# A change to a kernel

A Trainium2 kernel in raw Bass. Each change is traced through the code before it is run; then its result is given, and at the end why.

## The inputs

From the reference program:

~~~python
D_MODEL = 1024
BATCH = 1
SEQ = 256
DEPTH = 1
GRID_W = 64
CTX_LEN = 256
NORM_EPS = 1e-6
N_MOD = 6
NA_HEADS = 16
NA_HEAD_DIM = 64
NA_WIDTH = NA_HEADS * NA_HEAD_DIM
NA_KH = 8
NA_KW = 16
ROPE_BASE = 10000.0
SSD_WIDTH = 2 * D_MODEL
SSD_HEAD_DIM = 64
SSD_HEADS = SSD_WIDTH // SSD_HEAD_DIM
SSD_GROUPS = 4
SSD_STATE = 128
SSD_CONV = 5
SSD_CHUNK = 128
SSD_XBC = SSD_WIDTH + 2 * SSD_GROUPS * SSD_STATE
N_EXPERTS = 16
EXPERT_FF = 2048
EC_CAPACITY_FACTOR = 2
IN_COLS = 3 * NA_WIDTH + SSD_WIDTH + SSD_XBC + 2 * SSD_HEADS + 2 * D_MODEL
DEPTH_2 = 2
HEAD_DIM = 64
A_HEADS = 4
A_VDIM = 2 * HEAD_DIM
B_HEADS = 8
B_BRANCHES = ((128, 1), (512, 4), (2048, 16))
B_BLOCK = 128
C_HEADS = 16
C_Q_RANK = 384
C_KV_RANK = 256
C_NOPE = 64
C_ROPE = 32
C_VDIM = 64
C_SCALE = (C_NOPE + C_ROPE) ** -0.5
IDX_HEADS = 8
IDX_DIM = 64
IDX_ROPE = 32
TOPK_MAX = 256
Q_BLOCK = 128
D_FF = 4 * D_MODEL
PLE_DIM = 256
ROPE_THETA = 10000.0
EPS = 1e-6
N_EVEN = (DEPTH_2 + 1) // 2
F32 = jnp.float32
def setup_inputs(seed=0):
    out = dict(first_inputs(seed))
    for name, value in second_inputs(seed + 1).items():
        if name != "x":
            out[name + "_2"] = value
    return out
def setup_inputs(seed=0):
    import zlib
    import numpy as np
    out = dict(_drawn_inputs(seed))
    spreads = {}
    factors = {'norm_post_ffn': 3.268,
     'na_rpb': 7.136,
     'ssd_d_skip': 4.442,
     'g_cq_2': 2.743,
     'g_ckv_2': 5.435}
    for name, (base, spread) in spreads.items():
        noise = np.random.default_rng([zlib.crc32(name.encode()), seed]).standard_normal(out[name].shape)
        drawn = base * np.exp(spread * noise) if base else spread * noise
        out[name] = jnp.asarray(drawn.astype(out[name].dtype))
    for name, factor in factors.items():
        out[name] = (out[name] * factor).astype(out[name].dtype)
    return out
~~~

## The kernel

This version passes the check below. Parts that the changes do not touch are left out, as marked.

~~~python
from contextlib import ExitStack
import numpy as np
import concourse.bass as bass
from concourse import mybir
F32 = mybir.dt.float32
F32R = mybir.dt.float32r
ALU = mybir.AluOpType
ACT = mybir.ActivationFunctionType
AX = mybir.AxisListType
P = 128
L = 256
TT = L // P
D = 1024
KT = D // P
# ... lines 15 to 19 left out
WORK = 29120
NA_HEADS, GRID_W, NA_KH, NA_KW = 16, 64, 8, 16
SSD_W, SSD_HEADS, SSD_G, SSD_N, CONV = 2048, 32, 4, 128, 5
GB = SSD_W // SSD_G // P
GH = SSD_HEADS // SSD_G
NE, FF, CAP = 16, 2048, 32
A_HEADS, B_HEADS = 4, 8
# ... lines 27 to 32 stand in the diff
ADA_FIRST, ADA_SET = 4, 4
LAM_INIT = 0.2
# ... lines 35 to 93 left out
def blocks(w, kt, n):
    k, c = w.shape
    return w.reshape(k // (kt * P), kt, P, c // n, n).transpose(0, 3, 2, 1, 4).reshape(k // (kt * P), c // n, P, kt * n)
def layouts(v):
# ... lines 98 to 109 left out
    pc = [col(a["b_ada"][0])] + [col(a["norm_" + n][0]) for n in ("pre_mix", "post_mix", "pre_ffn", "post_ffn")]
# ... lines 111 to 131 left out
    for n, c0, c1, kt, width in (("qk", 0, 2 * D, KT, 256), ("v", 2 * D, z0, 4, 512), ("z", z0, x0, KT, 256), ("x", x0, bc0, KT, 256),
                                 ("bc", bc0, dt0, KT, SSD_N), ("dt", dt0, dt0 + 2 * SSD_HEADS, KT, 2 * SSD_HEADS),
                                 ("g", dt0 + 2 * SSD_HEADS, w.shape[1], KT, 256)):
# ... lines 135 to 138 left out
    for n, kt in (("gate", 2), ("up", 2), ("down", 4)):
# ... lines 140 to 142 left out
    for n, kt, width in (("mlp_in", KT, 256), ("mlp_out", 4, 512), ("ple_proj", 2, D), ("ple_gate", KT, 512)):
        out["w_" + n] = np.stack([blocks(w, kt, width) for w in a["w_" + n + "_2"]])
    ab = a["w_in_ab_2"][0].reshape(D, 6, 512)
    out["w_ab_qk"] = blocks(ab[:, [0, 1, 3, 4]].reshape(D, 4 * 512), KT, 256)
# ... lines 147 to 153 stand in the diff
    odd = np.concatenate([CNOPE + rotated, CNOPE + (rotated ^ 16), plain])
# ... lines 155 to 161 stand in the diff
def build(nc, d, out):
    es = ExitStack()
    with es:
        def sb(name, shape, dt=F32):
            return es.enter_context(nc.sbuf_tensor(name, shape, dt))
        def sem(name):
            return es.enter_context(nc.semaphore(name))
# ... lines 169 to 173 left out
        work = sb("work", [P, WORK])
        def parts_in_work(name, shape, at):
            return nc.alloc_sbuf_tensor_at(name, shape, F32R, offset=work_at + 4 * at)
# ... lines 177 to 192 left out
        gain = sb("gain", [P, 2, KT])
# ... lines 194 to 197 left out
        bank = [es.enter_context(nc.psum_tensor(f"bank{i}", [P, 512], F32)) for i in range(8)]
# ... lines 199 to 204 left out
        def pc(name, i, n=1):
            return pcol[:, PCOL[name] + i:PCOL[name] + i + n]
# ... lines 207 to 211 left out
            def take(self, *dims):
                n = int(np.prod(dims))
                v = work[:, self.at:self.at + n]
                self.at += n
                assert self.at <= self.end, self.at
                if len(dims) == 1:
                    return v
                names = "abcde"[:len(dims)]
                return v.rearrange(f"p ({' '.join(names)}) -> p {' '.join(names)}", **dict(zip(names, dims)))
# ... lines 221 to 225 left out
        chunk_used = sem("chunk_used")
        stage_end = sem("stage_end")
        gemm_ready, gemm_freed = sem("gemm_ready"), sem("gemm_freed")
        rows_ready = sem("rows_ready")
        dve_step, act_step, pool_step = sem("dve_step"), sem("act_step"), sem("pool_step")
# ... lines 231 to 244 left out
        def stepper(eng, s):
            def link(ins):
                counts[id(s)] = counts.get(id(s), 0) + 1
                ins.then_inc(s, 1)
                eng.wait_ge(s, counts[id(s)])
            return link
# ... lines 251 to 260 left out
        GROUP, groups = {}, 0
# ... lines 262 to 270 left out
        SPLIT = []
        def chunk(name, src, kt, n, released=None, split=False):
            if released is None:
                used[0] += 1
                released = (chunk_used, used[0])
            CHUNK[name] = len(chunks)
            NAME_OF[len(chunks)] = name
            chunks.append((src, kt, n, released))
            if split:
                assert kt * n <= SLOT // 2
                SPLIT.append(name)
# ... lines 282 to 324 left out
        UPS, DOWNS = DFF // 256, DFF // 512
# ... lines 326 to 328 left out
        pp_ready, pp_taken = sem("pp_ready"), sem("pp_taken")
# ... lines 330 to 344 left out
        for i, n in enumerate(("aq", "ak", "av", "bq", "bk", "bv")):
            if n[1] == "v":
                token_chunks(n, d["w_ab_v"], i // 3, GROUP[n] + TT)
# ... lines 348 to 358 stand in the diff
        def slot(name):
            c = CHUNK[name]
            _, kt, n, _ = chunks[c]
            return ring[:, c % SLOTS, 0:kt * n].rearrange("p (t n) -> p t n", t=kt)
        hi_made, lo_made = sem("hi_made"), sem("lo_made")
        def halves_of(name, memory):
            c = CHUNK[name]
            _, kt, n, _ = chunks[c]
            return [memory[:, c % SLOTS, i * SLOT // 2:i * SLOT // 2 + kt * n] for i in range(2)]
        def split_upper(act, name):
            c = CHUNK[name]
            act.wait_ge(slot_full[c % SLOTS], slot_count(c))
            act.copy(halves_of(name, ring_parts)[1], halves_of(name, ring)[0]).then_inc(hi_made, 1)
        def split_lower(dve, name):
            lo, hi = halves_of(name, ring_parts)
            dve.wait_ge(hi_made, SPLIT.index(name) + 1)
            dve.tensor_tensor(lo, halves_of(name, ring)[0], hi, ALU.subtract).then_inc(lo_made, 1)
        PIECE = 512
        def split_lower_pool(pool, name):
            lo, hi = halves_of(name, ring_parts)
            whole = halves_of(name, ring)[0]
            _, kt, n, _ = chunks[CHUNK[name]]
            pool.wait_ge(hi_made, SPLIT.index(name) + 1)
            for c in range(0, kt * n, PIECE):
                ins = pool.tensor_tensor(lo[:, c:c + PIECE], whole[:, c:c + PIECE], hi[:, c:c + PIECE], ALU.subtract)
            ins.then_inc(lo_made, 1)
# ... lines 385 to 388 left out
        def split_chunk(pe, name):
            _, kt, n, _ = chunks[CHUNK[name]]
            pe.wait_ge(lo_made, SPLIT.index(name) + 1)
            lo, hi = (x.rearrange("p (t n) -> p t n", t=kt) for x in halves_of(name, ring_parts))
            return hi, lo
        def product3(pe, out, a, b, start, stop):
            pe.matmul(out, a[0], b[0], start=start, stop=False)
            pe.matmul(out, a[0], b[1], start=False, stop=False)
            return pe.matmul(out, a[1], b[0], start=False, stop=stop)
        def slot_count(c):
            return 16 * (c // SLOTS + 1)
        def wait_chunk(pe, name):
            c = CHUNK[name]
            pe.wait_ge(slot_full[c % SLOTS], slot_count(c))
        def feat_groups(pe, name, blocks, rows, t0, t1, first, n_groups, ready=None):
# ... lines 404 to 429 left out
        def feat_groups_whole(pe, name, blocks, act, t0, t1, first, n_groups):
            w = slot(name)
            wait_chunk(pe, name)
            kt = chunks[CHUNK[name]][1]
            for i in range(n_groups):
                n = first + i
                if n >= 4:
                    pe.wait_ge(gemm_freed, n - 3)
                for k in range(kt):
                    last = pe.matmul(bank[n % 4][:, 0:t1 - t0], w[:, k, (blocks + i) * P:(blocks + i + 1) * P],
                                     act[:, k, t0:t1], start=k == 0, stop=k == kt - 1)
                last.then_inc(gemm_ready, 1)
        def token_groups_whole(pe, name, act, tiles, width, first):
            w = slot(name)
            wait_chunk(pe, name)
            kt = chunks[CHUNK[name]][1]
            for i in tiles:
                n = first + i
                if n >= 4:
                    pe.wait_ge(gemm_freed, n - 3)
                for k in range(kt):
                    last = pe.matmul(bank[n % 4][:, 0:width], act[:, k, i * P:(i + 1) * P], w[:, k, 0:width],
                                     start=k == 0, stop=k == kt - 1)
                last.then_inc(gemm_ready, 1)
# ... lines 454 to 476 left out
                    last.then_inc(rows_ready, 1)
        MERGE, EXPERTS, ATTENTION, MLP, PLE, LATENT = range(6)
# ... lines 479 to 488 stand in the diff
                act.wait_ge(ready, n)
                square = act.activation(junk[h], src, ACT.Square, accum_out=small[:, c + h:c + h + 1])
                if squared is None:
# ... lines 492 to 497 left out
            act.activation(small[:, c + 3:c + 4], small[:, c + 1:c + 2], ACT.Sqrt, bias=small[:, c + 2:c + 3], scale=1.0 / D).then_inc(done, 1)
# ... lines 499 to 501 left out
        def norm_dve(dve, end, t):
# ... lines 503 to 505 left out
            dve.wait_ge(norm_std, 2 * NORMED.index(end) + t + 1)
# ... lines 507 to 520 left out
        def wait_turned(pe, end, n):
            pe.wait_ge(hn_made, 4 * (end - 1) + n)
        def turn_tile(pe, end, t):
            for j in range(2):
                if end in NORMED:
                    pe.wait_ge(norm_done, 4 * NORMED.index(end) + 2 * t + j + 1)
                    src = xnm[:, t, :]
                else:
                    pe.wait_ge(x_done, 4 * end + 2 * t + j + 1)
                    src = xres[:, t, :]
# ... lines 531 to 538 stand in the diff
                src = turn_bank(end, t, j)[:, :].rearrange("p (k q) -> p k q", k=4)
                if mul is None:
                    dve.tensor_copy(dst, src).then_inc(hn_made, 1)
                    continue
                m = mul[:, 4 * j:4 * j + 4].unsqueeze(2).broadcast_to([P, 4, P])
                if not parts:
                    dve.tensor_tensor(dst, src, m, ALU.mult).then_inc(hn_made, 1)
                    continue
# ... lines 547 to 553 stand in the diff
            root_of_rows(act, [(ready, counts_of[2 * t + h], bank[4 + 2 * t + h][:, :]) for h in range(2)],
                         [junk[:, 2 * t + h, :] for h in range(2)], 32 + 8 * t, post_std, post_squared, 4 * POSTED.index(end) + 2 * t)
# ... lines 556 to 570 left out
        def gained(dve, end, tmp, t, h):
            dve.wait_ge(post_squared, 4 * POSTED.index(end) + 2 * t + h + 1)
            dve.tensor_tensor(tmp[:, 2 * t + h, :], bank[4 + 2 * t + h][:, :], grow[:, 512 * h:512 * h + 512], ALU.mult).then_inc(post_gained, 1)
        def residual(dve, end, tmp, t):
            link = stepper(dve, dve_step)
            c = 36 + 8 * t
            dve.wait_ge(post_std, 2 * POSTED.index(end) + t + 1)
            link(dve.reciprocal(small[:, c:c + 1], small[:, c - 1:c]))
            dve.wait_ge(post_gained, 4 * POSTED.index(end) + 2 * t + 2)
            for h in range(2):
                x = x_halves[t][h]
                dve.scalar_tensor_tensor(x, tmp[:, 2 * t + h, :], small[:, c:c + 1], x, ALU.mult, ALU.add).then_inc(x_done, 1)
        def close_dve(dve, end, tmp, mul=None, parts=False, together=False):
# ... lines 584 to 645 left out
        def ada_act(act):
# ... lines 647 to 655 left out
            hi, whole = halves_of("q0_0", ring_parts)[1], halves_of("q0_0", ring)[0]
# ... lines 657 to 675 left out
        def ada_pool(pool):
            lo, hi = halves_of("q0_0", ring_parts)
            whole = halves_of("q0_0", ring)[0]
            pool.wait_ge(hi_made, 1)
            for c in range(1024, 2048, PIECE):
                ins = pool.tensor_tensor(lo[:, c:c + PIECE], whole[:, c:c + PIECE], hi[:, c:c + PIECE], ALU.subtract)
# ... lines 682 to 716 left out
        def ada_dve(dve):
# ... lines 718 to 730 left out
            lo, hi = halves_of("q0_0", ring_parts)
# ... lines 732 to 793 left out
        def rope_act(act, group, extra=None):
# ... lines 795 to 799 left out
            if extra is not None:
                dst, src = extra
# ... lines 802 to 811 left out
        def roped_groups(pe, name, rows, t1, swap, between, ready=None, extra={}):
# ... lines 813 to 821 left out
        def rope_dve(dve, cos, sin, outs):
# ... lines 823 to 831 left out
            for i, (dst, p0, p1) in enumerate(outs):
                ins = dve.tensor_tensor(dst, rp[p0:p1, 0, :], rp[p0:p1, 1, :], ALU.add)
# ... lines 834 to 880 left out
        def att_dve(dve, A, after, lam_of=None, between={}):
# ... lines 882 to 945 left out
        def head_values(A, v, PT, heads, causal, first, store, banks=(4, 5)):
# ... lines 947 to 1004 left out
        def first_queries(pe):
            x = [t[:, :, 0:L] for t in hT]
            def add(w, b, k, i, first=False, last=False):
                return pe.matmul(bank[b][:, 0:L], w[:, k, b % 2 * P:b % 2 * P + P], x[i][:, k, :], start=first, stop=last,
                                 skip_group_check=True)
# ... lines 1010 to 1262 left out
        cin = r3.take(2, 2, L + 4)
# ... lines 1264 to 1997 left out
        HALF = NE // 2
# ... lines 1999 to 2041 left out
        def route_dve(dve):
# ... lines 2043 to 2066 left out
            src = affT
            for r in range(CAP // 8):
                link(dve.max(top[0:NE, r, :], src[0:NE, :]))
                link(dve.match_replace(left[0:NE, :], top[0:NE, r, :], src[0:NE, :], -1.0))
                src = left
# ... lines 2072 to 2119 left out
        def expert_pe(pe, e, e2):
            first = type(e) is int and e == 0
            rows = xgT[:, HALF] if first else xg[:, e2]
# ... lines 2123 to 2197 left out
        def expert_dve(dve, e, e2, at):
            dve.wait_ge(scattered, 4 * e + 4)
            dve.tensor_scalar(xg[:, e2], xgT[:, bass.ds(e + at, 1)].rearrange("p e k c -> p (e k) c"), 1.0, None, ALU.mult).then_inc(xg_staged, 1)
# ... lines 2201 to 2221 left out
        def expert_dve_first(dve, e):
# ... lines 2223 to 2229 left out
            for half in range(2):
                p0 = 64 * half
                dve.tensor_scalar(pg[p0:p0 + 64, e, half, :], PgT[p0:p0 + 64, e, :], 1.0, None, ALU.mult).then_inc(pg_staged, 1)
            dve.wait_ge(gate_acted, e + 2)
# ... lines 2234 to 2245 stand in the diff
        gterm = rm.take(2, 512)
        PLE_AT = WORK - 2 * L - TT * D - 512
        rm = Region(PLE_AT)
        ppl = rm.take(TT, D)
# ... lines 2250 to 2266 left out
        def take_ple(act, l, i):
            t, h = i // 2, i % 2
# ... lines 2269 to 2275 stand in the diff
                    n = GROUP[f"up{l}"] + 2 * i + b
                    pe.wait_ge(gemm_freed, n - 3)
                    if 2 * i + b in (0, 3):
                        pe.wait_ge(pp_taken, 4 * l + (3 if i == 0 else 4))
# ... lines 2280 to 2287 stand in the diff
                w = split_chunk(pe, f"dn{l}{i}{h}")
                for k in range(4):
                    last = product3(pe, bank[4 + 2 * t + h][:, :], [x[:, 4 * i + k, t * P:(t + 1) * P] for x in hid], [x[:, k, :] for x in w],
# ... lines 2291 to 2302 stand in the diff
                        turn_tile(pe, MLP + 3 * l, 0)
                    last = part(DOWNS - 2, h, t)
                    if t == 1:
                        last.then_inc(chunk_used, 1)
                    part(DOWNS - 1, h, t).then_inc(rows_ready, 1)
        def units_of(l):
            return [f"up{l}{i}" for i in range(UPS)] + [f"dn{l}{i}{h}" for i, h in DOWN_ORDER]
        SPLIT_EARLY = 2
        def mlp_act(act, l):
# ... lines 2312 to 2327 stand in the diff
            round_hid(2 * UPS - 1)
            for u in units[UPS + SPLIT_EARLY + 1:]:
                split_upper(act, u)
            close_act(act, MLP + 3 * l, rows_ready, [ROWS[f"dn{l}"] + j + 1 for j in range(4)], tmpm)
        def mlp_dve(dve, l):
            units = units_of(l)
# ... lines 2334 to 2349 stand in the diff
                split_lower(dve, u)
            dve.wait_ge(grow_loaded, 16 * (2 * l + 2))
# ... lines 2352 to 2358 left out
        def ple_pe(pe, l):
            end = MLP + 3 * l
            for t in range(TT):
                if t == 1:
                    turn_tile(pe, end, 1)
                for h in range(2):
# ... lines 2365 to 2368 left out
                    for k in range(KT):
                        if h == 0 and k % 4 == 0:
                            wait_turned(pe, end, (2, 2, 3, 4)[2 * t + k // 4])
                        last = pe.matmul(bank[n % 4][:, :], hn[:, k, t * P:(t + 1) * P], wg[:, k, :], start=k == 0, stop=k == KT - 1)
                    last.then_inc(gemm_ready, 1)
                    if l == 0 and t == 1 and h == 0:
# ... lines 2375 to 2402 stand in the diff
            pool.dma_start(pT, d["pT"][l].rearrange("(k p) n -> p k n", p=P)).then_inc(pT_in, 16)
        r6 = Region(AFTER_N + KT * L, ROPE0)
# ... lines 2405 to 2413 left out
        lam_sub_sum, lam_sub_root, av_ready, av_stored, sub_done, sub_ready, sub_out = (sem(n) for n in (
# ... lines 2415 to 2430 left out
        def ab_proj_act(act):
            split_upper(act, "ak_0")
            for t in "ab":
# ... lines 2434 to 2438 left out
                for i in range(TT):
                    n = GROUP[t + "v"] + i
                    act.wait_ge(gemm_ready, n + 1)
                    act.copy(v_ab[t][:, i, :], bank[n % 4][:, :]).then_inc(gemm_freed, 1)
# ... lines 2443 to 2509 left out
        def ab_att_act(act):
# ... lines 2511 to 2515 left out
            act.activation(sub[:, 1, :], sub[:, 0, :], ACT.Sqrt, bias=epsc[:, :], scale=1.0 / P).then_inc(lam_sub_root, 1)
# ... lines 2517 to 2519 left out
        def ab_att_dve(dve):
# ... lines 2521 to 2528 left out
            dve.tensor_reduce(sub[:, 0, :], oA2, AX.X, ALU.add).then_inc(lam_sub_sum, 1)
# ... lines 2530 to 2534 left out
            def take_a(dve, r):
                dve.wait_ge(sub_ready, r + 1)
                for i in range(2):
                    dve.tensor_scalar(obT[:, 2 * r + i, :], bank[5][:, i * L:i * L + L], pc("sub", 0), None, ALU.mult).then_inc(sub_out, 1)
            att_dve(dve, AB, AB.hooks[1], between={3: scale_a, 8: lambda dve: take_a(dve, 0), 11: lambda dve: take_a(dve, 1)})
            dve.wait_ge(grow_loaded, 16)
            close_dve(dve, ATTENTION, tmp_o, pc("mlp_pre2", 0, 8), parts=True)
# ... lines 2542 to 2557 stand in the diff
        acc = r9.take(TT, L)
        bsel = r9.take(TT, L)
# ... lines 2560 to 2566 stand in the diff
        (c_std, c_norm, c_rot, ct_ready, ct_out, ix_ready, ix_relu, ix_added) = (sem(n) for n in (
             "c_std", "c_norm", "c_rot", "ct_ready", "ct_out", "ix_ready", "ix_relu", "ix_added"))
        AC = Attention(2 * C_HEADS, 1, lambda u: causal_w(unit(u)[1]), lambda u: bsel[:, unit(u)[1], 0:causal_w(unit(u)[1])], C_SCALE, lambda i: s_c[:, i % SOFT, :], pr_c,
                       lambda u: PT_c[:, head_of(u) % 3, 0:unit(u)[1] + 1, unit(u)[1] * P:unit(u)[1] * P + P], (3, 6))
        AC.together = 1
# ... lines 2572 to 2626 stand in the diff
            att_pe(pe, AC, scores, AC.hooks[0])
            pe.wait_ge(att_stored, (AC.values_first + C_HEADS) // 2)
            rows_product(pe, "o1", oTc, lambda pe: turn_tile(pe, LATENT, 0))
            ple_products(pe, 1, LATENT)
        def c_act(act):
            link = stepper(act, act_step)
            junk = acc.rearrange("p t l -> p (t l)")
            def latent_root(t, j):
                at, n = ((0, CQ), (CQ, CKV))[j]
                act.wait_ge(gemm_freed, GROUP["cin"] + (2, 2, 3, 4)[2 * t + j])
# ... lines 2637 to 2664 stand in the diff
                act.wait_ge(gemm_ready, n + 1)
                act.copy(v_c[:, t, 512 * h:512 * h + 512], bank[n % 4][:, :]).then_inc(gemm_freed, 1)
            for h in range(C_HEADS):
                n = GROUP["uq"] + h
                act.wait_ge(gemm_ready, n + 1)
                act.copy(q_c[:, h, :], bank[n % 4][:, 0:L]).then_inc(gemm_freed, 1)
            att_act(act, AC, AC.hooks[2])
# ... lines 2672 to 2677 stand in the diff
                pool.tensor_tensor(q_c[:, h, :], q_c[:, h, :], tb(("cq_even", "cq_odd")[h % 2]), ALU.mult).then_inc(q_rotated, 1)
        def c_dve(dve):
            link = stepper(dve, dve_step)
# ... lines 2681 to 2691 stand in the diff
                        if not odd:
                            link(ins)
                else:
                    ins = dve.tensor_copy(kiT, b[:, 0:L])
                ins.then_inc(ct_out, 1)
            r0 = CQ + CKV
            def rotate_keys(t):
# ... lines 2699 to 2709 left out
                dve.tensor_copy(kr[:, 2:4, :], cct[:, t, r0 + 64:r0 + 96].unsqueeze(1).broadcast_to([P, 2, 32])).then_inc(c_rot, 1)
            def normalise_latents(t, j):
                at, n = ((0, CQ), (CQ, CKV))[j]
# ... lines 2713 to 2715 left out
                x = cct[:, t, at:at + n]
                dve.tensor_scalar(x, x, stc[:, 8 + i:9 + i], None, ALU.mult).then_inc(c_norm, 1)
            dve.wait_ge(gemm_freed, GROUP["cin"] + 2)
# ... lines 2719 to 2724 stand in the diff
            dve.wait_ge(gemm_freed, GROUP["cin"] + 4)
            normalise_latents(1, 1)
            rotate_keys(1)
            link(dve.tensor_scalar(wi, cct[:, :, CW - IDX_HEADS:CW], IDX_HEADS ** -0.5 * HD ** -0.5, None, ALU.mult))
# ... lines 2729 to 2736 stand in the diff
                    dve.wait_ge(gemm_freed, g)
                dve.tensor_tensor(qi[:, h, :], bank[g % 4][:, 0:L], tb("ci"), ALU.mult).then_inc(gemm_freed, 1)
            for qt in range(TT):
                w = causal_w(qt)
                a, m = acc[:, qt, 0:w], mask_of(0, qt)
                for h in range(IDX_HEADS):
                    n = IDX_HEADS * qt + h
                    dve.wait_ge(ix_relu, n + 1)
                    dve.scalar_tensor_tensor(a, relu[:, n % 2, 0:w], wi[:, qt, h:h + 1], m if h == 0 else a, ALU.mult, ALU.add).then_inc(ix_added, 1)
                    dve.wait_ge(ix_added, n + 1)
            for qt in range(TT):
# ... lines 2748 to 2751 left out
                    link(dve.match_replace(a, top9, a, -3e38))
# ... lines 2753 to 2758 stand in the diff
        out_in = sem("out_in")
        block = es.enter_context(nc.Block())
        @block.sync
        def _(sp):
            sp.dma_start(cc, d["cc"]).then_inc(first_in, 16)
            sp.dma_start(ident, d["cst"][:, 0:P]).then_inc(first_in, 16)
            def load(c):
                src, kt, n, _ = chunks[c]
                if c >= SLOTS and chunks[c - SLOTS] is not None:
                    sp.wait_ge(*chunks[c - SLOTS][3])
                sp.dma_start(ring[:, c % SLOTS, 0:kt * n], src).then_inc(slot_full[c % SLOTS], 16)
# ... lines 2770 to 2938 left out
~~~

## The check

Each version is built for the chip and then run in the instruction-level simulator with its race detector on. The run must end, and the outputs must be finite and agree with the reference within bounds. A version can fail by a data race, a semaphore race, a deadlock, NaN or inf, wrong values, a read of memory that it has not written, or a refusal by the build. The simulator fills memory that was never written with NaN and refuses most reads of bytes that still belong to an earlier tile.

## Change 1, to the kernel above

~~~diff
--- before.py
+++ after.py
@@ -27,6 +27,7 @@
 C_HEADS, CQ, CKV, CROPE, CNOPE = 16, 384, 256, 32, 64
 IDX_HEADS, TOPK = 8, 64
 C_SCALE = (CNOPE + CROPE) ** -0.5
+CW = CQ + CKV + CROPE + 64 + IDX_HEADS
 DFF = 4096
 SKIP0 = 4 * SSD_HEADS + 4 * HD
 BIASES = 5
@@ -147,7 +148,7 @@
     out["w_ab_v"] = blocks(ab[:, [2, 5]].reshape(D, 2 * 512), 4, 512)
     out["w_oab"], out["w_oc"] = blocks(a["w_out_ab_2"][0], KT, 512), blocks(a["w_out_c_2"][0], KT, 512)
     c = a["w_in_c_2"][0]
-    out["w_c0"], out["w_c1"] = blocks(c[:, 0:512], KT, 512), blocks(c[:, 512:], KT, c.shape[1] - 512)
+    out["w_c0"], out["w_c1"] = blocks(c[:, 0:512], 4, 512), blocks(c[:, 512:], KT, c.shape[1] - 512)
     uq = a["w_uq_2"][0].reshape(CQ, C_HEADS // 2, 2, CNOPE + CROPE)
     plain, rotated = np.arange(CNOPE), np.arange(CROPE)
     even = np.concatenate([plain, CNOPE + rotated, CNOPE + (rotated ^ 16)])
@@ -155,7 +156,7 @@
     out["w_uq"] = blocks(np.stack([uq[:, :, 0][:, :, even], uq[:, :, 1][:, :, odd]], 2).reshape(CQ, -1), 3, D)
     qi = a["w_qi_2"][0].reshape(CQ, IDX_HEADS, 64)
     out["w_qi"] = qi[:, :, np.concatenate([rotated, rotated ^ 16, 32 + rotated, 32 + rotated])].reshape(CQ, -1)
-    out["w_qi"] = blocks(out["w_qi"], 3, D)
+    out["w_qi"] = blocks(out["w_qi"], 3, 512)
     out["w_uk"] = blocks(a["w_uk_2"][0].reshape(CKV, -1), 2, D)
     out["w_uv"] = blocks(a["w_uv_2"][0].reshape(CKV, -1), 2, D)
     return {k: np.ascontiguousarray(x) for k, x in out.items()}
@@ -348,11 +349,13 @@
             else:
                 feature_chunks(n, d["w_ab_qk"], 2 * (i - i // 3), 2, GROUP[n])
         second_layer_chunks(0, d["w_oab"])
-        chunk("cin1", d["w_c1"][0, 0], KT, 232, (gemm_ready, GROUP["cin"] + 4))
-        chunk("cin0", d["w_c0"][0, 0], KT, 512, (gemm_ready, GROUP["cin"] + 3))
-        chunk("qi", d["w_qi"][0, 0], 3, D, (gemm_ready, GROUP["qi"] + IDX_HEADS))
-        chunk("uk", d["w_uk"][0, 0], 2, D, (gemm_ready, GROUP["uk"] + C_HEADS // 2))
-        chunk("uv", d["w_uv"][0, 0], 2, D, (gemm_ready, GROUP["uv"] + 4))
+        chunk("cin0_0", d["w_c0"][0, 0], 4, 512, None, True)
+        chunk("cin1", d["w_c1"][0, 0], KT, CW - 512, (gemm_ready, GROUP["cin"] + 4), True)
+        chunk("cin0_1", d["w_c0"][1, 0], 4, 512, (gemm_ready, GROUP["cin"] + 3), True)
+        for i in range(2):
+            chunk(f"qi_{i}", d["w_qi"][0, i], 3, 512, (gemm_ready, GROUP["qi"] + 4 * i + 4), True)
+        chunk("uk", d["w_uk"][0, 0], 2, D, (gemm_ready, GROUP["uk"] + C_HEADS // 2), True)
+        chunk("uv", d["w_uv"][0, 0], 2, D, (gemm_ready, GROUP["uv"] + 4), True)
         for i in range(2):
             chunk(f"uq{i}", d["w_uq"][0, i], 3, D, (gemm_ready, GROUP["uq"] + 8 * i + 8))
         second_layer_chunks(1, d["w_oc"])
@@ -479,10 +482,10 @@
         POSTED, NORMED = [0, 1, 2, 3, 5, 6], [0, 1, 2, 4, 5]
         x_halves = [[xres[:, t, 512 * h:512 * h + 512] for h in range(2)] for t in range(TT)]
         hn = work[:, 0:KT * L].rearrange("p (k l) -> p k l", k=KT)
-        hn_hi = parts_in_work("hn_hi", [P, KT, L], 0)
         xnm = work[:, KT * L:KT * L + TT * D].rearrange("p (t n) -> p t n", t=TT)
         AFTER_N = KT * L + TT * D
-        hn_lo = parts_in_work("hn_lo", [P, KT, L], AFTER_N)
+        hn_parts = parts_in_work("hn_parts", [P, 2, AFTER_N // L, L], 0)
+        hn_hi, hn_lo = (hn_parts[:, i, 0:KT, :] for i in range(2))
         def root_of_rows(act, halves, junk, c, done, squared=None, first=0):
             link = stepper(act, act_step)
             for h, (ready, n, src) in enumerate(halves):
@@ -531,8 +534,9 @@
                 for k in range(4):
                     last = pe.transpose(turn_bank(end, t, j)[:, k * P:(k + 1) * P], src[:, (4 * j + k) * P:(4 * j + k + 1) * P], ident)
                 last.then_inc(turn_ready, 1)
-        def turned_tile(dve, end, t, mul=None, parts=False):
+        def turned_tile(dve, end, t, mul=None, parts=False, lower=None):
             link = stepper(dve, dve_step)
+            lower = hn_lo if lower is None else lower
             for j in range(2):
                 dve.wait_ge(turn_ready, 4 * end + 2 * t + j + 1)
                 dst = hn[:, 4 * j:4 * j + 4, t * P:(t + 1) * P]
@@ -547,7 +551,7 @@
                 link(dve.tensor_tensor(hn_hi[:, 4 * j:4 * j + 4, t * P:(t + 1) * P], src, m, ALU.mult))
                 for k in range(4):
                     i = 4 * j + k
-                    ins = dve.scalar_tensor_tensor(hn_lo[:, i, t * P:(t + 1) * P], src[:, k, :], mul[:, i:i + 1],
+                    ins = dve.scalar_tensor_tensor(lower[:, i, t * P:(t + 1) * P], src[:, k, :], mul[:, i:i + 1],
                                                    hn_hi[:, i, t * P:(t + 1) * P], ALU.mult, ALU.subtract)
                 ins.then_inc(hn_made, 1)
         def post_act(act, end, ready, counts_of, junk, t):
@@ -2234,12 +2238,13 @@
             dve.wait_ge(up_ready, e + 1)
             dve.tensor_tensor(hid[:, e, :], bank[1][:, :], sg[:, e, :], ALU.mult).then_inc(hid_done, 1)
         tab_in, pT_in = sem("tab_in"), sem("pT_in")
-        hid_relu, hid_squared, hid_rounded = sem("hid_relu"), sem("hid_squared"), sem("hid_rounded")
+        hid_crossed, hid_squared, hid_rounded, hid_made = sem("hid_crossed"), sem("hid_squared"), sem("hid_rounded"), sem("hid_made")
         HID = AFTER_N + KT * L
         hid_hi = parts_in_work("hid_hi", [P, DFF // P, L], HID)
         hid_lo = parts_in_work("hid_lo", [P, DFF // P, L], HID + DFF // P * L)
         rm = Region(HID + 2 * DFF // P * L)
-        hid_r = rm.take(2, L)
+        HID_BUFS = 4
+        hid_s = rm.take(HID_BUFS, L)
         tmpm = xnm.rearrange("p t (h n) -> p (t h) n", h=2)
         rm = Region(AFTER_N)
         gs = rm.take(TT, D)
@@ -2269,7 +2274,6 @@
             act.wait_ge(pp_ready, 4 * l + i + 1)
             act.copy(ppl[:, t, 512 * h:512 * h + 512], ple_bank(i)[:, :]).then_inc(pp_taken, 1)
         def mlp_pe(pe, l):
-            rows = hn_hi, hn_lo
             for i in range(UPS):
                 w = split_chunk(pe, f"up{l}{i}")
                 for b in range(2):
@@ -2280,8 +2284,10 @@
                     for k in range(KT):
                         if i == 0 and b == 0 and k % 4 == 0:
                             wait_turned(pe, (ATTENTION, LATENT)[l], 3 + k // 4)
-                        last = product3(pe, bank[n % 4][:, 0:L], [x[:, k, b * P:(b + 1) * P] for x in w], [x[:, k, :] for x in rows],
-                                        k == 0, k == KT - 1)
+                        hi, lo = (x[:, k, b * P:(b + 1) * P] for x in w)
+                        pe.matmul(bank[n % 4][:, :].rearrange("p (i l) -> p i l", i=2), hi, hn_parts[:, :, k, :],
+                                  start=k == 0, stop=False, skip_group_check=True)
+                        last = pe.matmul(bank[n % 4][:, 0:L], lo, hn_hi[:, k, :], start=False, stop=k == KT - 1, skip_group_check=True)
                     last.then_inc(gemm_ready, 1)
             hid = hid_hi, hid_lo
             def part(i, h, t):
@@ -2291,12 +2297,12 @@
                                     i == 0 and k == 0, i == DOWNS - 1 and k == 3)
                 return last
             for i in range(DOWNS - 2):
-                pe.wait_ge(gemm_freed, GROUP[f"up{l}"] + 4 * i + 4)
+                pe.wait_ge(hid_made, 2 * UPS * l + 4 * i + 4)
                 for h in range(2):
                     for t in range(TT):
                         last = part(i, h, t)
                     last.then_inc(chunk_used, 1)
-            pe.wait_ge(gemm_freed, GROUP[f"up{l}"] + 2 * UPS)
+            pe.wait_ge(hid_made, 2 * UPS * (l + 1))
             for t in range(TT):
                 for h in range(2):
                     if t == 1 and h == 1:
@@ -2312,16 +2318,15 @@
             units = units_of(l)
             split_upper(act, units[SPLIT_EARLY])
             def round_hid(m):
-                n = GROUP[f"up{l}"] + m
-                act.wait_ge(hid_squared, 32 * l + m + 1)
-                act.copy(hid_hi[:, m, :], bank[n % 4][:, 0:L]).then_inc(hid_rounded, 1)
+                act.wait_ge(hid_squared, 2 * UPS * l + m + 1)
+                act.copy(hid_hi[:, m, :], hid_s[:, m % HID_BUFS, :]).then_inc(hid_rounded, 1)
             for i in range(UPS):
                 for m in (2 * i, 2 * i + 1):
                     n = GROUP[f"up{l}"] + m
                     act.wait_ge(gemm_ready, n + 1)
-                    if m >= 2:
-                        act.wait_ge(hid_squared, 32 * l + m - 1)
-                    act.activation(hid_r[:, m % 2, :], bank[n % 4][:, 0:L], ACT.Relu).then_inc(hid_relu, 1)
+                    if m >= HID_BUFS:
+                        act.wait_ge(hid_made, 2 * UPS * l + m - HID_BUFS + 1)
+                    act.copy(hid_s[:, m % HID_BUFS, :], bank[n % 4][:, L:2 * L]).then_inc(hid_crossed, 1)
                     if m >= 1:
                         round_hid(m - 1)
                 split_upper(act, units[i + SPLIT_EARLY + 1])
@@ -2334,16 +2339,18 @@
             dve.wait_ge(lo_made, SPLIT.index(units[SPLIT_EARLY]))
             split_lower(dve, units[SPLIT_EARLY])
             def lower_hid(m):
-                n = GROUP[f"up{l}"] + m
-                dve.wait_ge(hid_rounded, 32 * l + m + 1)
-                dve.tensor_tensor(hid_lo[:, m, :], bank[n % 4][:, 0:L], hid_hi[:, m, :], ALU.subtract).then_inc(gemm_freed, 1)
+                dve.wait_ge(hid_rounded, 2 * UPS * l + m + 1)
+                dve.tensor_tensor(hid_lo[:, m, :], hid_s[:, m % HID_BUFS, :], hid_hi[:, m, :], ALU.subtract).then_inc(hid_made, 1)
             for i in range(UPS):
                 for m in (2 * i, 2 * i + 1):
-                    b = bank[(GROUP[f"up{l}"] + m) % 4][:, 0:L]
-                    dve.wait_ge(hid_relu, 32 * l + m + 1)
-                    dve.tensor_tensor(b, b, hid_r[:, m % 2, :], ALU.mult).then_inc(hid_squared, 1)
+                    n = GROUP[f"up{l}"] + m
+                    s = hid_s[:, m % HID_BUFS, :]
+                    dve.wait_ge(hid_crossed, 2 * UPS * l + m + 1)
+                    dve.tensor_tensor(s, s, bank[n % 4][:, 0:L], ALU.add).then_inc(gemm_freed, 1)
                     if m >= 1:
                         lower_hid(m - 1)
+                    dve.wait_ge(gemm_freed, n + 1)
+                    dve.scalar_tensor_tensor(s, s, 0.0, s, ALU.max, ALU.mult).then_inc(hid_squared, 1)
                 split_lower(dve, units[i + SPLIT_EARLY + 1])
             lower_hid(2 * UPS - 1)
             for u in units[UPS + SPLIT_EARLY + 1:]:
@@ -2375,28 +2382,37 @@
                         turn_tile(pe, PLE, 0)
         def ple_act(act, l):
             n = GROUP[f"ple{l}"]
+            if l == 0:
+                split_upper(act, "cin0_0")
+                split_upper(act, "cin1")
             act.wait_ge(gemm_freed, n)
             for t in range(TT):
                 for h in range(2):
+                    if l == 0 and t == 1 and h == 1:
+                        split_upper(act, "cin0_1")
                     act.wait_ge(gemm_ready, n + 2 * t + h + 1)
                     act.activation(gs[:, t, 512 * h:512 * h + 512], bank[(n + 2 * t + h) % 4][:, :], ACT.Sigmoid).then_inc(gemm_freed, 1)
                 if l == 0:
                     norm_act(act, PLE, t)
         def ple_dve(dve, l):
+            if l == 0:
+                split_lower(dve, "cin0_0")
+                split_lower(dve, "cin1")
+            link = stepper(dve, dve_step)
             for t in range(TT):
                 for h in range(2):
                     n = GROUP[f"ple{l}"] + 2 * t + h
                     dve.wait_ge(gemm_freed, n + 1)
                     dve.wait_ge(pp_taken, 4 * l + 4)
-                    dve.tensor_tensor(gterm[:, h, :], ppl[:, t, 512 * h:512 * h + 512], gs[:, t, 512 * h:512 * h + 512], ALU.mult).then_inc(gate_put, 1)
-                    dve.wait_ge(gate_put, 4 * l + 2 * t + h + 1)
+                    link(dve.tensor_tensor(gterm[:, h, :], ppl[:, t, 512 * h:512 * h + 512], gs[:, t, 512 * h:512 * h + 512], ALU.mult))
                     x = x_halves[t][h]
                     dve.tensor_tensor(x, x, gterm[:, h, :], ALU.add).then_inc(x_done, 1)
                 dve.wait_ge(x_done, 4 * (PLE + 3 * l) + 2 * t + 2)
                 if l == 0:
+                    if t == 1:
+                        split_lower(dve, "cin0_1")
                     norm_dve(dve, PLE, t)
-                    turned_tile(dve, PLE, t, pc("mix_pre2", 8, 8))
-        gate_put = sem("gate_put")
+                    turned_latent_input(dve, t)
         def ple_pool(pool, l):
             if l:
                 pool.wait_ge(pp_ready, 4 * l)
@@ -2542,16 +2558,18 @@
         ro = Region(r6.at)
         tmp_o = ro.take(4, 512)
         r9 = Region(AFTER_N)
-        CW = CQ + CKV + CROPE + 64 + IDX_HEADS
         cct = r9.take(TT, CW)
         cqT = r9.take(3, L)
-        ckvT = r9.take(2, L)
+        latT_hi, latT_lo = (parts_in_work(n, [P, 5, L], r9.at + 5 * L * i) for i, n in enumerate(("latT_hi", "latT_lo")))
+        oTc = work[:, r9.at:r9.at + KT * L].rearrange("p (k l) -> p k l", k=KT)
+        r9.take(2, 5, L)
         krep = r9.take(TT, P)
         kirep = r9.take(TT, P)
         rot = r9.take(2, TT, 64)
         kiT = r9.take(L)
         wi = r9.take(TT, IDX_HEADS)
         qi = r9.take(IDX_HEADS, L)
+        cin_lo = parts_in_work("cin_lo", [P, KT, L], r9.at)
         q_c = r9.take(C_HEADS, L)
         k_c = r9.take(C_HEADS, L)
         v_c = r9.take(TT, D)
@@ -2560,7 +2578,6 @@
         top9 = r9.take(8)
         relu = r9.take(2, L)
         s_c, pr_c, PT_c = r9.take(SOFT, L), r9.take(AHEAD, L), r9.take(3, TT, L)
-        oTc = r9.take(KT, L)
         stc = r9.take(12)
         tmp_c = q_c.rearrange("p h l -> p (h l)")[:, 0:2 * D].rearrange("p (j n) -> p j n", j=4)
         q_rotated, sel_done = sem("q_rotated"), sem("sel_done")
@@ -2572,55 +2589,89 @@
         AC.values_first = counted["values"]
         AC.hooks = head_values(AC, v_c, PT_c, C_HEADS, True, counted["values"], lambda blk: oTc[:, blk, :])
         N_TURNED = 7
+        C_PRODUCTS, C_LOWERED = ("cin0_0", "cin1", "cin0_1", "qi_0", "qi_1"), ("uk", "uv")
+        lat_rounded, ROUNDED_ROWS = xn_rounded, TT
+        latT = latT_hi, latT_lo
+        def turned_latent_input(dve, t):
+            turned_tile(dve, PLE, t, pc("mix_pre2", 8, 8), True, cin_lo)
         def c_pe(pe):
-            wait_turned(pe, PLE, 2)
-            token_groups_whole(pe, "cin1", hn, [0], 232, GROUP["cin"])
-            token_groups_whole(pe, "cin0", hn, [0], 512, GROUP["cin"] + 1)
+            rows = hn_hi, cin_lo
+            def cin_part(n, t, name, first, kt, width):
+                w = split_chunk(pe, name)
+                for k in range(kt):
+                    if (first + k) % 4 == 0:
+                        wait_turned(pe, PLE, 2 * t + (first + k) // 4 + 1)
+                    last = product3(pe, bank[n % 4][:, 0:width], [x[:, first + k, t * P:(t + 1) * P] for x in rows],
+                                    [x[:, k, :] for x in w], first + k == 0, first + k == KT - 1)
+                return last
+            n = GROUP["cin"]
+            pe.wait_ge(gemm_freed, n - 3)
+            cin_part(n, 0, "cin1", 0, KT, CW - 512).then_inc(gemm_ready, 1)
+            pe.wait_ge(gemm_freed, n - 2)
+            cin_part(n + 1, 0, "cin0_0", 0, 4, 512)
             turn_tile(pe, PLE, 1)
-            wait_turned(pe, PLE, 4)
-            token_groups_whole(pe, "cin0", hn, [1], 512, GROUP["cin"] + 1)
-            token_groups_whole(pe, "cin1", hn, [1], 232, GROUP["cin"] + 2)
-            srcs = [cct[:, :, i * P:(i + 1) * P] for i in range(5)] + [krep, kirep]
+            cin_part(n + 1, 0, "cin0_1", 4, 4, 512).then_inc(gemm_ready, 1)
+            pe.wait_ge(gemm_freed, n - 1)
+            cin_part(n + 2, 1, "cin0_0", 0, 4, 512).then_inc(chunk_used, 1)
+            cin_part(n + 2, 1, "cin0_1", 4, 4, 512).then_inc(gemm_ready, 1)
+            pe.wait_ge(gemm_freed, n)
+            cin_part(n + 3, 1, "cin1", 0, KT, CW - 512).then_inc(gemm_ready, 1)
+            srcs = [cct[:, :, i * P:(i + 1) * P] for i in range(5)] + [kirep, krep]
             def turn_block(i):
                 if i >= 2:
                     pe.wait_ge(ct_out, i - 1)
                 for t in range(TT):
                     last = pe.transpose(bank[6 + i % 2][:, t * P:(t + 1) * P], srcs[i][:, t, :], ident)
                 last.then_inc(ct_ready, 1)
+            def latent_group(name, n, w, c, first, kt):
+                pe.wait_ge(gemm_freed, n - 3)
+                for k in range(kt):
+                    last = product3(pe, bank[n % 4][:, 0:L], [x[:, k, c:c + P] for x in w], [x[:, first + k, :] for x in latT],
+                                    k == 0, k == kt - 1)
+                last.then_inc(gemm_ready, 1)
+            def index_queries(half):
+                w = split_chunk(pe, f"qi_{half}")
+                for i in range(4):
+                    latent_group("qi", GROUP["qi"] + 4 * half + i, w, i * P, 0, 3)
             pe.wait_ge(c_norm, 3)
             for i in range(3):
                 turn_block(i)
             pe.wait_ge(ct_out, 3)
-            feat_groups_whole(pe, "qi", 0, cqT, 0, L, GROUP["qi"], 4)
+            index_queries(0)
             pe.wait_ge(c_norm, 4)
             turn_block(3)
             turn_block(4)
             pe.wait_ge(c_rot, 2)
             turn_block(5)
             turn_block(6)
-            feat_groups_whole(pe, "qi", 4, cqT, 0, L, GROUP["qi"] + 4, 4)
-            pe.wait_ge(ct_out, N_TURNED)
-            feat_groups_whole(pe, "uk", 0, ckvT, 0, L, GROUP["uk"], C_HEADS // 2)
+            index_queries(1)
+            pe.wait_ge(gemm_freed, GROUP["uk"])
+            w = split_chunk(pe, "uk")
             for n in range(2 * IDX_HEADS):
                 qt, h = n // IDX_HEADS, n % IDX_HEADS
+                if n == 0:
+                    pe.wait_ge(ct_out, 6)
                 if n >= 2:
                     pe.wait_ge(ix_relu, n - 1)
                 pe.matmul(bank[4 + n % 2][:, 0:causal_w(qt)], qi[:, h, qt * P:(qt + 1) * P], kiT[:, 0:causal_w(qt)],
                           start=True, stop=True).then_inc(ix_ready, 1)
-            wait_chunk(pe, "uv")
-            w = slot("uv")
+                if n % 2:
+                    latent_group("uk", GROUP["uk"] + n // 2, w, n // 2 * P, 3, 2)
+            w = split_chunk(pe, "uv")
             for i in range(4):
                 h, t = i // 2, i % 2
                 n = GROUP["uv"] + i
                 pe.wait_ge(gemm_freed, n - 3)
                 for k in range(2):
-                    last = pe.matmul(bank[n % 4][:, :], ckvT[:, k, t * P:(t + 1) * P], w[:, k, 512 * h:512 * h + 512], start=k == 0, stop=k == 1)
+                    last = product3(pe, bank[n % 4][:, :], [x[:, 3 + k, t * P:(t + 1) * P] for x in latT],
+                                    [x[:, k, 512 * h:512 * h + 512] for x in w], k == 0, k == 1)
                 last.then_inc(gemm_ready, 1)
             for i in range(2):
                 feat_groups_whole(pe, f"uq{i}", 0, cqT, 0, L, GROUP["uq"] + 8 * i, C_HEADS // 2)
             pe.wait_ge(gemm_freed, GROUP["uq"] + C_HEADS)
             pe.wait_ge(q_rotated, C_HEADS)
             pe.wait_ge(sel_done, 1)
+            pe.wait_ge(ct_out, N_TURNED)
             def scores(pe, u, b):
                 h, qt = head_of(u), unit(u)[1]
                 return pe.matmul(b[:, 0:causal_w(qt)], q_c[:, h, qt * P:(qt + 1) * P], k_c[:, h, 0:causal_w(qt)], start=True, stop=True)
@@ -2637,28 +2688,42 @@
                 link(act.activation(junk[:, 0:n], cct[:, t, at:at + n], ACT.Square, accum_out=stc[:, 2 * j + t:2 * j + t + 1]))
                 act.activation(stc[:, 4 + 2 * j + t:5 + 2 * j + t], stc[:, 2 * j + t:2 * j + t + 1], ACT.Sqrt, bias=epsc[:, :],
                                scale=1.0 / n).then_inc(c_std, 1)
+            def round_latent(i):
+                act.wait_ge(ct_ready, i + 1)
+                gain = pc("cq", i) if i < 3 else pc("ckv", i - 3)
+                act.activation(latT_hi[:, i, :], bank[6 + i % 2][:, 0:L], ACT.Copy, scale=gain).then_inc(lat_rounded, 1)
             for i, (c, t) in enumerate(((1, 0), (0, 0), (0, 1), (1, 1))):
                 n = GROUP["cin"] + i
                 act.wait_ge(gemm_ready, n + 1)
                 w = (512, CW - 512)[c]
                 act.copy(cct[:, t, 512 * c:512 * c + w], bank[n % 4][:, 0:w]).then_inc(gemm_freed, 1)
+                if i == 0:
+                    split_upper(act, "qi_0")
                 if i == 1:
                     latent_root(0, 0)
                     latent_root(0, 1)
                 elif i >= 2:
                     latent_root(1, i - 2)
+            for i in range(3):
+                round_latent(i)
+            split_upper(act, "qi_1")
+            for i in range(3, 5):
+                round_latent(i)
+            for name in C_LOWERED:
+                split_upper(act, name)
             act.wait_ge(gemm_freed, GROUP["uk"])
-            for b in range(C_HEADS // 2):
-                n = GROUP["uk"] + b
-                act.wait_ge(gemm_ready, n + 1)
-                link(act.copy(k_c[0:64, 2 * b, :], bank[n % 4][0:64, 0:L]))
-                act.copy(k_c[64:128, 2 * b + 1, :], bank[n % 4][64:128, 0:L]).then_inc(gemm_freed, 1)
             for n in range(2 * IDX_HEADS):
                 w = causal_w(n // IDX_HEADS)
                 act.wait_ge(ix_ready, n + 1)
                 if n >= 2:
                     act.wait_ge(ix_added, n - 1)
                 act.activation(relu[:, n % 2, 0:w], bank[4 + n % 2][:, 0:w], ACT.Relu).then_inc(ix_relu, 1)
+                if n % 2:
+                    b = n // 2
+                    g = GROUP["uk"] + b
+                    act.wait_ge(gemm_ready, g + 1)
+                    link(act.copy(k_c[0:64, 2 * b, :], bank[g % 4][0:64, 0:L]))
+                    act.copy(k_c[64:128, 2 * b + 1, :], bank[g % 4][64:128, 0:L]).then_inc(gemm_freed, 1)
             for i in range(4):
                 h, t = i // 2, i % 2
                 n = GROUP["uv"] + i
@@ -2672,6 +2737,9 @@
             split_upper(act, units_of(1)[0])
             close_attention_act(act, 1, LATENT, rows_ready, [ROWS["o1"] + j + 1 for j in range(4)], tmp_c)
         def c_pool(pool):
+            pool.wait_ge(lo_made, SPLIT.index(C_LOWERED[0]))
+            for name in C_LOWERED:
+                split_lower_pool(pool, name)
             pool.wait_ge(tab_in, 48)
             for h in range(C_HEADS):
                 pool.wait_ge(gemm_freed, GROUP["uq"] + h + 1)
@@ -2681,11 +2749,13 @@
             def turned_block(i):
                 b = bank[6 + i % 2]
                 dve.wait_ge(ct_ready, i + 1)
-                if i < 3:
-                    ins = dve.tensor_scalar(cqT[:, i, :], b[:, 0:L], pc("cq", i), None, ALU.mult)
-                elif i < 5:
-                    ins = dve.tensor_scalar(ckvT[:, i - 3, :], b[:, 0:L], pc("ckv", i - 3), None, ALU.mult)
-                elif i == 5:
+                if i < 5:
+                    gain = pc("cq", i) if i < 3 else pc("ckv", i - 3)
+                    if i < 3:
+                        dve.tensor_scalar(cqT[:, i, :], b[:, 0:L], gain, None, ALU.mult)
+                    dve.wait_ge(lat_rounded, ROUNDED_ROWS + i + 1)
+                    ins = dve.scalar_tensor_tensor(latT_lo[:, i, :], b[:, 0:L], gain, latT_hi[:, i, :], ALU.mult, ALU.subtract)
+                elif i == 6:
                     for odd in range(2):
                         p = slice(64 - 64 * odd, 128 - 64 * odd)
                         ins = dve.tensor_copy(k_c[p, odd:C_HEADS:2, :], b[p, 0:L].unsqueeze(1).broadcast_to([64, C_HEADS // 2, L]))
@@ -2719,6 +2789,7 @@
             rotate_keys(0)
             normalise_latents(0, 0)
             normalise_latents(0, 1)
+            split_lower(dve, "qi_0")
             normalise_latents(1, 0)
             for i in range(3):
                 turned_block(i)
@@ -2729,8 +2800,10 @@
             dve.wait_ge(tab_in, 48)
             for h in range(IDX_HEADS):
                 g = GROUP["qi"] + h
+                if h == 0:
+                    split_lower(dve, "qi_1")
                 if h == 4:
-                    for i in range(3, N_TURNED):
+                    for i in range(3, N_TURNED - 1):
                         turned_block(i)
                 dve.wait_ge(gemm_ready, g + 1)
                 if h == 0:
@@ -2753,6 +2826,7 @@
                 link(dve.tensor_scalar(a, a, -2e38, NEG, ALU.is_gt, ALU.mult))
                 link(dve.tensor_tensor(bsel[:, qt, 0:w], a, m, ALU.add))
             dve.sem_inc(sel_done, 1)
+            turned_block(N_TURNED - 1)
             att_dve(dve, AC, AC.hooks[1])
             dve.wait_ge(grow_loaded, 48)
             close_dve(dve, LATENT, tmp_c, pc("mlp_pre2", 8, 8), parts=True)
~~~

### Trace

1. Hunks in order.
 - `CW` moves to the top; its value is 384+256+32+64+8 = 744.
 - `w_c0` becomes two 4×512 blocks and `w_qi` two 3×512 blocks.
 - Chunks `cin0_0, cin1, cin0_1, qi_0, qi_1, uk, uv` are now split.
 - `hn_parts` replaces two separate tensors.
 - `turned_tile` gains `lower`.
 - The hid path moves to `hid_s` (4 buffers) with `hid_crossed` and `hid_made`.
 - The up product becomes one 512-wide matmul plus one 256-wide.
 - `ple_act`/`ple_dve` split the cin chunks, and `gate_put` becomes `link`.
 - `latT_hi/lo`, `cin_lo` and `oTc` are placed in r9.
 - `c_pe`, `c_act`, `c_pool` and `c_dve` are reordered. They use banks 0-3, 4-5 and 6-7 and `lat_rounded = xn_rounded`.

2. Addresses in words. AFTER_N = 8·256+2·1024 = 4096. `hn_parts` has 16 rows per half, so half 1 starts at 4096, where `hn_lo` was. HID is 6144; `hid_hi` ends at 14336, `hid_lo` at 22528, `hid_s` at 23552. PLE_AT is 29120−512−2048−512 = 26048, so `hid_s` stays below it. In r9, cct is 4096-5584, cqT ends at 6352, latT_hi at 7632, latT_lo at 8912, krep at 9168, kirep at 9424, rot at 9680, kiT at 9936, wi at 9952, qi at 12000. `cin_lo` is 12000-14048 inside q_c. The region's change is +2560−512−2048 = 0, so space holds.

3. Do the aliases clash? oTc (6352-8400) lies on latT. It is stored after values matmuls, which PE issues after the uv products, and matmuls complete in program order. q_c is written after `act.wait_ge(gemm_ready, n + 1)` for uq, later on PE than every `cin_lo` read. cct row t=1 overlaps gs row 1, but group n+2 needs the turn of tile 1, which follows DVE's last gs read. These are ordered.

4. Up product. With k=0, `start=True` covers all 512 columns: hi·hn_hi on the left, hi·hn_lo on the right. The lo matmul then adds to columns 0:256 with `start=False`. No second first-matmul clears the bank, so the sums survive. 512 fp32 is exactly one bank.

5. hid loop. At m=0, ACT copies bank columns 256:512 to slot 0 and sets `hid_crossed` 1. DVE adds the left half, frees the bank, waits for its own `gemm_freed` n+1, and squares. At m=1, ACT crosses slot 1, then `round_hid(0)` waits for squared 1. DVE adds slot 1, then `lower_hid(0)` waits for rounded 1. At m=4, ACT waits `hid_made` 1, which `lower_hid(0)` gave in DVE's trip 1. At m=31 it waits 28, given in trip 28. No cycle appears. PE's down products wait on `hid_made` 4i+4 and finally 32(l+1), and `hid_rounded` precedes each, so both parts exist. `max(s,0)·s` is the square of relu.

6. Split order. SPLIT lists cin0_0, cin1, cin0_1, qi_0, qi_1, uk, uv, then layer 1's units. ACT's `split_upper` calls follow that order. DVE lowers the first five, and Pool waits `lo_made` at the index of uk before lowering uk and uv. Sizes are 2048, 1856, 2048, 1536, 1536, 2048, 2048, at most what `up` chunks use (8·256). The value of SLOTS is left out. At four slots, each wanted chunk's predecessor is released by PE work that does not need the wanted chunk.

7. cin. Group n uses cin1 and hn rows 0-7 for t=0. Group n+1 does cin0_0, then the turn of tile 1, then cin0_1. DVE lowers cin0_1 in ple t=1 before `norm_dve`, so the turn's `norm_done` is reachable. cin0_0 is released by `chunk_used` after n+2, cin0_1 at ready +3, cin1 at +4, each after its last reader.

8. Turn blocks. `turn_block(i)` writes bank 6+i%2 after `ct_out` i−1, meaning block i−2 left that bank. Block 5 is now kirep, which goes to kiT; block 6 is krep, drained after `sel_done`, and PE waits `ct_out` 7 before scores. PE waits `ct_out` 6 before the index products and uk. `index_queries(1)` needs DVE to lower qi_1 at h=0; ACT rounds that after blocks 0-2. No deadlock.

9. Who reads banks 6 and 7 now? ACT: `act.wait_ge(ct_ready, i + 1)`, then `act.activation(latT_hi[:, i, :], bank[6 + i % 2][:, 0:L], ACT.Copy, scale=gain)`. DVE: `dve.wait_ge(ct_ready, i + 1)`, and for i<3 `dve.tensor_scalar(cqT[:, i, :], b[:, 0:L], gain, ...)`, and only then `dve.wait_ge(lat_rounded, ROUNDED_ROWS + i + 1)`. Does anything order the two reads? For i=0 both are released by `ct_ready` 1 and read bank 6, partitions 0-127, columns 0:256. ACT never waits on DVE's tensor_scalar there, and DVE's wait on ACT comes after it. For i=1 the same holds on bank 7, for i=2 on bank 6. For i=3 and 4 the only DVE read follows the wait, so those are ordered.

10. Does a read against a read count? The Trainium skill's PSUM page says ScalarE and VectorE touching one bank and quadrant together raises a collision, reads against reads included, and readers mostly get wrong data. The kernel elsewhere respects this: `gained` waits `post_squared` before DVE reads a bank that ACT's Square reads, although it takes no value from that Square. So the unordered pair in step 9 is a real bank conflict.

11. Remaining places. uk groups use banks n%4 while the index products use 4 and 5; ACT copies uk after each odd relu, and PE waits on `gemm_freed` n−3, so this runs through. k_c halves written by ACT (rows 0:64 for even heads) and by block 6 (rows 64:128 for even heads) are disjoint. `xn_rounded`'s earlier increments are left out; the offset TT cannot be checked here.

12. Weighing. Arithmetic, addresses and waits hold. The one fault found is step 9: ACT and DVE are both released by the same `ct_ready` to read banks 6 and 7 for blocks 0 to 2. The forecast is a PSUM bank conflict reported by the race detector, with doubt only about whether it treats two reads as a conflict.

Verdict before the run: it fails with a data race (chance of passing: 40 in 100).

### Result

The version failed with a data race.

~~~text
PsumBankConflict: PSUM bank conflict (core 0): Activation READ(bank6) and the earlier DVE READ(bank6) both use PSUM bank 6, partitions 0-31, and nothing orders them: the earlier instruction is DVE instruction #1200 and engine Activation is only synchronized with DVE instructions through #1199.
Prior Instruction I-13672 : DVE TensorScalarPtr wait:S[ct_ready]>=1 out=[dt.float32@work_set+5584:[[29120, 128], [1, 256]]] in=[dt.float32@bank6_set:[[512, 128], [1, 256]], dt.float32@pcol_set+272:[[278, 128], [1, 1]]] op0=AluOpType.mult reverse0=False op1=AluOpType.bypass reverse1=False apply_transpose=False is_tensor_scalar_addr=False is_scalar_tensor_tensor=False is_tensor_tensor_scan=False negate_second_output=False 
Current Instruction I-10612 : ACT Activation wait:S[ct_ready]>=1 out=[dt.float32r@latT_hi_63_set:[[1280, 128], [1, 256]]] in=[dt.float32@bank6_set:[[512, 128], [1, 256]], 0, dt.float32@pcol_set+272:[[278, 128], [1, 1]], 0] func=ActivationFunctionType.Copy  update:S[xn_rounded]++1
~~~

## Trying a fix

Step 9 names this fault: instruction #1200 is its `tensor_scalar` into `cqT`, reading bank 6, and I-10612 is `round_latent` on that bank. DVE's wait on `lat_rounded` has to precede both DVE reads; moving it also covers blocks 1 and 2.

~~~diff
--- before.py
+++ after.py
@@ -2752,7 +2752,7 @@
                 if i < 5:
                     gain = pc("cq", i) if i < 3 else pc("ckv", i - 3)
+                    dve.wait_ge(lat_rounded, ROUNDED_ROWS + i + 1)
                     if i < 3:
                         dve.tensor_scalar(cqT[:, i, :], b[:, 0:L], gain, None, ALU.mult)
-                    dve.wait_ge(lat_rounded, ROUNDED_ROWS + i + 1)
                     ins = dve.scalar_tensor_tensor(latT_lo[:, i, :], b[:, 0:L], gain, latT_hi[:, i, :], ALU.mult, ALU.subtract)
                 elif i == 6:
~~~

ACT now finishes its read before either DVE read starts. Its next read of that bank follows PE's transpose, which waits for `ct_out` from DVE's second read. ACT needs nothing from the moved `tensor_scalar`, so no cycle forms, and no count or space changes. The risk is a second fault behind this one: the count `ROUNDED_ROWS` rests on left-out lines, and the reordered index, `uk` and attention parts have not been reached. A pass is likely. Chance of passing: 79 in 100.

The patched version passed the check.

The patched version passed the simulator's check (not run on a chip), so the fault is cured. It gives up no part of the change. "has to precede both DVE reads" is too strong: a wait in ACT on DVE's `tensor_scalar` would also order the pair. The message names block 0 alone (bank 6, `ct_ready` 1); that blocks 1 and 2 had the same fault follows from the code, as step 9 says. The forecast says openly that `ROUNDED_ROWS` rests on left-out lines.

## Why change 1 failed

The deciding rule is on the Trainium skill's PSUM page: two engines on one bank and quadrant at once collide, reads included, and colliding reads mostly return wrong data. Before the change, the printed drain of these blocks was DVE's `tensor_scalar` alone; `round_latent` did not exist, so there was no second reader to order. A chip could return wrong data whenever the two reads overlap.

The trace in hindsight. The forecast was right. Step 9 decided it, and step 10 applied the correct rule, that reads against reads collide.

One sub-claim is false. Step 7 says `cin0_0` is released by `chunk_used` "after n+2", but the line is `cin_part(n + 2, 1, "cin0_0", 0, 4, 512).then_inc(chunk_used, 1)`: the increment comes midway through group n+2, before its `cin0_1` half. It still follows the last reader of `cin0_0`.

Step 6 assumed four slots, and step 11 left the earlier `xn_rounded` increments open; the patched version passed with both as they stood. The first result closes the doubt in step 12, whether two reads count.

To carry over. When a change gives a PSUM bank a second reading engine in the same 32-partition quadrant, check that one engine's read is ordered after the other's completion, by a direct wait or through another engine. A shared wait on the producer does not order the two reads, and reads that overlap in time collide.
